# A change to a kernel

A Trainium2 kernel in Tile. Each change is traced through the code before it is run; then its result is given, and at the end why.

## The inputs

From the reference program:

~~~python
D_MODEL = 1024
BATCH = 1
SEQ = 512
DEPTH = 1
CTX_LEN = 256
GRID_W = 64
CHUNK = 64
EPS = 1e-6
A_HEADS = 8
A_DK = 128
A_DV = 128
A_CONV = 3
B_HEADS = 8
B_DK = 128
B_DV = 128
P_HEADS = 8
P_NKEYS = 128
P_EXPERTS = P_NKEYS * P_NKEYS
P_TOPK = 16
P_DQ = 128
P_BLOCK = 128
A_QKV = A_HEADS * (2 * A_DK + A_DV)
A_GATE = A_HEADS * A_DV
A_AB = 4 * A_HEADS
B_QK = B_HEADS * B_DK
B_V = B_HEADS * B_DV
MERGE_G = 2 * D_MODEL
SPLIT_IDX = (A_QKV,
             A_QKV + A_GATE,
             A_QKV + A_GATE + A_AB,
             A_QKV + A_GATE + A_AB + B_QK,
             A_QKV + A_GATE + A_AB + 3 * B_QK,
             A_QKV + A_GATE + A_AB + 3 * B_QK + B_V,
             A_QKV + A_GATE + A_AB + 3 * B_QK + 2 * B_V)
N_IN = A_QKV + A_GATE + A_AB + 3 * B_QK + 2 * B_V + MERGE_G
kernel_name = 'hybrid_gdn_hgrn2_peer_prefix_dit'
~~~

The reference program's inputs, by name, type and shape:

~~~text
x: float32 [1, 512, 1024]
c: float32 [1, 1024]
ctx: float32 [1, 256, 1024]
c_ctx: float32 [1024]
w_ada: float32 [1, 1024, 6144]
b_ada: float32 [1, 6144]
norm1_w: float32 [1, 1024]
w_in: float32 [1, 1024, 11296]
conv_w: float32 [1, 3, 3072]
a_log: float32 [1, 2, 8]
dt_bias: float32 [1, 2, 8]
gdn_norm_w: float32 [1, 128]
lb_logits: float32 [2, 1024]
hg_norm_w: float32 [1, 128]
w_pa: float32 [1, 1024, 1024]
w_pb: float32 [1, 1024, 1024]
w_o: float32 [1, 1024, 1024]
norm2_w: float32 [1, 1024]
w_query: float32 [1, 1024, 2048]
sub_keys: float32 [1, 8, 2, 128, 128]
expert_u: float32 [1, 16384, 1024]
expert_v: float32 [1, 16384, 1024]
final_norm_w: float32 [1024]
~~~

## The kernel

This version passes the check below. Parts that the changes do not touch are left out, as marked.

~~~python
import math
from itertools import chain
from contextlib import ExitStack
import concourse.bass as bass
import concourse.tile as tile
from concourse import mybir
from concourse.bass import IndirectOffsetOnAxis
F32 = mybir.dt.float32
F32R = mybir.dt.float32r
BF = mybir.dt.bfloat16
F16 = mybir.dt.float16
I32 = mybir.dt.int32
U32 = mybir.dt.uint32
AF = mybir.ActivationFunctionType
OP = mybir.AluOpType
AX = mybir.AxisListType.X
PSUM = bass.MemoryType.PSUM
DRAM = bass.MemoryType.DRAM
EPS = 1e-6
NL = 512
NCX = 256
NT = NL + NCX
D = 1024
KD = 8
NH = 8
NSEL = 128
NEG = -3.0e38
GSC = 32768.0
SEGS = ((0, 1, 16), (1, 2, 8), (2, 4, 8), (4, 8, 4), (8, 16, 1))
NCAND = sum((a1 - a0) * nb for a0, a1, nb in SEGS)
GT = 16
EG = 8
LA = 12
NS = 56
NR = 5
U0 = 7
UW = 20
GR = 0.9
UP = 3
UV = 16
UE = 2
TL = 2
GE = 1.0
F0 = 18
FH = 22
FL = 35
WS = 14
WF = 37
NFB = 10
SPB = 1
KB = 1
RB0 = 3
RW = 2
CVB = 2
E2B = 1
def program(nc, tc, A, out, dbg=None):
    V, S, G, T, Y = nc.vector, nc.scalar, nc.gpsimd, nc.tensor, nc.sync
    top = ExitStack()
    const = top.enter_context(tc.tile_pool(name="const", bufs=1))
    rings = []
    RB = [RB0]
    dram = top.enter_context(tc.tile_pool(name="dram", bufs=1, space=DRAM))
    def show(name, ap):
        if dbg is not None:
            dbg(name, ap)
    def cst(shape, name, dt=F32):
        return const.tile(shape, dt, name=name)
    def bc(ap, n):
        return ap[:, :, None].to_broadcast([ap.shape[0], ap.shape[1], n])
    def bm(ap, n):
        return ap[:, None, :].to_broadcast([ap.shape[0], n, ap.shape[1]])
    def bcast_dram(src, n, off=0):
        return bass.AP(tensor=src.tensor, offset=src.offset + off, ap=[[0, 128], [1, n]])
    def wload(src, shape, eng=None, pool=None, bufs=None):
        raw = rings[-1].tile(shape, F32, name="wraw", bufs=RW)
        Y.dma_start(raw, src)
        bufs = bufs or RB[0]
        lo = (pool or rings[-1]).tile(shape, F32R, name="wlo", bufs=bufs)
        hi = (pool or rings[-1]).tile(shape, F32R, name="whi", bufs=bufs)
        S.copy(hi, raw)
        (eng or V).tensor_tensor(lo, raw, hi.bitcast(F32), op=OP.subtract)
        return hi, lo
    def mm3(o, Lh, Ll, Rh, Rl, first, last):
        T.matmul(o, Lh, Rh, start=first, stop=False)
        T.matmul(o, Lh, Rl, start=False, stop=False)
        T.matmul(o, Ll, Rh, start=False, stop=last)
    p12 = ExitStack()
    hp = p12.enter_context(tc.tile_pool(name="hp", bufs=1))
    rings.append(p12.enter_context(tc.tile_pool(name="ring", bufs=1)))
    def hct(shape, name, dt=F32):
        return hp.tile(shape, dt, name=name)
# ... lines 92 to 112 left out
    tmp_ = tmpx.enter_context(tc.tile_pool(name="tmpc", bufs=1, side="right"))
    jp = tmp_.tile([128, 128], I32, name="jp")
    G.iota(jp, pattern=[[1, 128]], base=0, channel_multiplier=-1)
    V.tensor_scalar(ident, jp, 0.0, None, op0=OP.is_equal)
    j64 = tmp_.tile([128, 64], I32, name="j64")
    jl = tmp_.tile([128, 64], I32, name="jl")
    pl = tmp_.tile([128, 64], I32, name="pl")
# ... lines 120 to 124 left out
    V.tensor_scalar(m_st[0], j64, 0.0, None, op0=OP.is_lt)
    V.tensor_scalar(m_st[1], j64, 0.0, None, op0=OP.is_gt)
    V.tensor_scalar(m_in[0], j64, 0.0, None, op0=OP.is_ge)
    V.tensor_scalar(m_in[1], j64, 0.0, None, op0=OP.is_le)
    xr = tmp_.tile([128, 64], I32, name="xr")
    xf = tmp_.tile([128, 64], F32, name="xf")
    xg = tmp_.tile([128, 64], F32, name="xg")
    V.tensor_tensor(xr, jl, pl, op=OP.bitwise_xor)
# ... lines 133 to 141 left out
    r16 = tmp_.tile([128, 16, 16], I32, name="r16")
    o16 = tmp_.tile([128, 8, 2, 16], I32, name="o16")
    G.iota(r16, pattern=[[1, 16], [-1, 16]], base=0, channel_multiplier=0)
    G.iota(o16, pattern=[[0, 8], [1, 2], [0, 16]], base=0, channel_multiplier=0)
    V.tensor_scalar(i16, r16, 0.0, None, op0=OP.is_equal)
    V.tensor_scalar(mk1, r16, 1.0, None, op0=OP.is_equal)
# ... lines 148 to 167 left out
    V.tensor_scalar(nA, nA, -1.0, None, op0=OP.mult)
    def rsqrt(dst, src, scale=1.0, eps=EPS):
        V.tensor_scalar(dst, src, scale, eps, op0=OP.mult, op1=OP.add)
        n = 1
        for x in dst.shape[1:]:
            n *= x
        G.tensor_tensor(dst, dst, mhalf[:dst.shape[0], :n], op=OP.pow)
    oaD = dram.tile([NH, 128, NL], F32, name="oaD")
    obD = dram.tile([NH, 128, NL], F32, name="obD")
# ... lines 177 to 180 left out
    ps = p12.enter_context(tc.tile_pool(name="ps", bufs=1, space=PSUM))
    hTx = ExitStack()
    phT = hTx.enter_context(tc.tile_pool(name="phT", bufs=1))
    hTh = phT.tile([128, KD, NT], F32R, name="hTh")
    hTl = phT.tile([128, KD, NT], F32R, name="hTl")
    def bank(shape, name):
        return ps.tile(shape, F32, name=name, tag="a", bufs=3)
    def quad():
        return ps.tile([128, 4, 128], F32, name="quad", tag="s", bufs=2)
    def pj(shape, name):
        return ps.tile(shape, F32, name=name, tag="pj", bufs=3)
    def proj(g, ctx):
        hi, lo = wload(A["w_c"][g], [128, KD, 128])
        r = [pj([128, NL], "pcl"), pj([128, NCX], "pcx") if ctx else None]
        for p, sl in zip(r, (slice(0, NL), slice(NL, NT))):
            if p is not None:
                for k in range(KD):
                    mm3(p, hi[:, k], lo[:, k], hTh[:, k, sl], hTl[:, k, sl], k == 0, k == KD - 1)
                    if k % 2:
                        yield
        return r
    def mixed(*gens):
        g = [[x[0], 0, x[1], True, len(x) > 2] for x in gens]
        while any(x[3] and not x[4] for x in g):
            x = min((x for x in g if x[3]), key=lambda x: (x[1] + 1) / x[2])
            x[1] += 1
            x[3] = next(x[0], x) is not x
            yield
    def weave(*gens):
        for _ in mixed(*gens):
            pass
    pgx = ExitStack()
    pg = pgx.enter_context(tc.tile_pool(name="pg", bufs=1))
    wab = pg.tile([128, KD, 32], F32, name="wab")
    wabh = pg.tile([128, KD, 128], F32R, name="wabh")
    wabl = pg.tile([128, KD, 128], F32R, name="wabl")
    for w in (wabh, wabl):
        G.tensor_scalar(w[:, :, 32:], bm(ident[:, 32:], KD), 0.0, None, op0=OP.mult)
    with tc.tile_pool(name="p0", bufs=1) as p0:
        ss = p0.tile([128, 6], F32, name="ss")
        rs = p0.tile([128, 6], F32, name="rs")
        xts = []
        for b in range(6):
            xt = p0.tile([128, D], F32, name="xt", bufs=6)
            Y.dma_start(xt, A["x_scan"][b * 128:(b + 1) * 128] if b < 4 else A["ctx"][(b - 4) * 128:(b - 3) * 128])
            scr = p0.tile([128, D], F32, name="scr")
# ... lines 227 to 232 left out
        part = [p0.tile([128, NL], F32, name=f"part{z}") for z in range(2)]
        for k in range(KD):
            w = p0.tile([128, 4, NL], F32, name="wada", bufs=5)
# ... lines 236 to 246 left out
        ar = p0.tile([2, 3, NL], F32, name="ar")
# ... lines 248 to 260 left out
        for k in range(KD):
            for z, bs in ((0, (0, 1, 2, 3)), (1, (4, 5))):
# ... lines 263 to 267 left out
                hf = p0.tile([128, NL], F32, name="hf", bufs=4)
# ... lines 269 to 273 left out
    def nat(ap):
        return ap.rearrange("p (c r) -> p r c", r=8)
# ... lines 276 to 280 left out
    edS = hct([128, 2, 6, 8], "edS")
    def turned(t, p, steps, b0, n, x):
        sd, sb, sx = steps
        u = t[p:p + 64]
        return bass.AP(tensor=u.tensor, offset=u.offset + sd + (b0 + n - 1) * sb,
                       ap=[list(u.ap[0]), [-sd, 2], [-sb, n], [sx, x]])
    def slot(i, ctx):
        j = i // 2
        return (0, 4 + j if ctx else j) if i % 2 == 0 else (1, 5 - j if ctx else 3 - j)
    rowsD = dram.tile([16, NT], F32, name="rowsD")
    rowsE = dram.tile([16, 2, 6, 64], F32, name="rowsE")
    with pgx:
# ... lines 293 to 296 left out
        abT = pg.tile([32, NT], F32, name="abT")
# ... lines 298 to 302 left out
        ab = pg.tile([128, 6, 32], F32, name="ab")
        V.tensor_copy(ab, pt)
        show("ab", ab)
        z = pg.tile([128, 6, 16], F32, name="z")
        V.tensor_tensor(z, ab[:, :, 0:16], bm(dtb, 6), op=OP.add)
        e = pg.tile([128, 6, 16], F32, name="e")
        V.tensor_scalar(e, z, -1.0, None, op0=OP.mult)
        V.tensor_tensor(e, e, z, op=OP.min)
        S.activation(e, e, AF.Exp)
        w_ = pg.tile([128, 6, 16], F32, name="w_")
        V.tensor_scalar(w_, e, 2.0, None, op0=OP.add)
        V.reciprocal(w_, w_)
        V.tensor_mul(w_, w_, e)
        w2 = pg.tile([128, 6, 16], F32, name="w2")
        V.tensor_mul(w2, w_, w_)
        q = pg.tile([128, 6, 16], F32, name="q_")
# ... lines 319 to 321 left out
        V.scalar_tensor_tensor(q, q, 1.0, w_, op0=OP.add, op1=OP.mult)
        V.tensor_scalar(q, q, 2.0, None, op0=OP.mult)
        V.scalar_tensor_tensor(q, z, 0.0, q, op0=OP.max, op1=OP.add)
        g = pg.tile([128, 6, 16], F32, name="g")
        V.tensor_tensor(g, q, bm(nA, 6), op=OP.mult)
# ... lines 327 to 342 left out
        for d in range(2):
            pr = [quad(), quad()]
            rw = pg.tile([8, NT], F32, name="rw", bufs=2)
# ... lines 346 to 355 left out
        for b0, n in ((0, 4), (4, 2)):
            V.tensor_copy(edS[64:128, :, b0:b0 + n], turned(ed, 64, (8, 16, 1), b0, n, 8))
    order = {0: ([0, 1, 2, 3], list(range(8))), 1: ([3, 2, 1, 0], list(range(7, -1, -1)))}
    def blk(c, ctx):
        return (4 if ctx else 0) + c // 2, slice(64 * (c % 2), 64 * (c % 2) + 64), c % 2
    fillx = ExitStack()
    pf = fillx.enter_context(tc.tile_pool(name="pf", bufs=1, side="right"))
    spF = dram.tile([NH, 128, 2, NT], F32, name="spF")
    spV = dram.tile([NH, 128, NT], F32, name="spV")
    spQ = dram.tile([NH, 128, NL], F32, name="spQ")
    spG = dram.tile([NH, 128, NL], F32, name="spG")
    spM = dram.tile([16, 128, NL], F32, name="spM")
    spilled = []
    def spill(g, ctx, func, dst):
        pl, px = yield from proj(g, ctx)
        t = pf.tile([128, NT], F32, name="sp", bufs=SPB)
        S.activation(t[:, :NL], pl, func)
        if ctx:
            S.activation(t[:, NL:], px, func)
        Y.dma_start(dst, t if ctx else t[:, :NL])
        spilled.append(g)
        yield
# ... lines 378 to 384 left out
    pbg = bgx.enter_context(tc.tile_pool(name="pbg", bufs=1, side="right"))
    rowD = dram.tile([4, D], F32, name="rowD")
    def ada_rows():
        cols = pbg.tile([128, 32], F32, name="cols")
        for q_ in range(4):
            for i in range(2):
                o = (2 + q_) * D + 512 * i
                acc = pbg.tile([128, 512], F32, name="bacc", bufs=1)
                for k in range(KD):
                    w = pbg.tile([128, 512], F32, name="bw", bufs=2)
# ... lines 395 to 409 left out
        rows = pbg.tile([32, 128], F32, name="rows")
# ... lines 411 to 413 left out
    with tc.tile_pool(name="pA", bufs=1) as pA:
        gap = pA.tile([128, NT + 3], F32, name="gap")
# ... lines 416 to 418 left out
        prob = pA.tile([112, 16, 16], F32, name="prob")
        V.memset(prob, 0.0)
        WG = NT + 1
        TB = pA.tile([128, 2, 6, 128], F32, name="TB")
        G.memset(TB, 0.0)
        def diag(t, z):
            return t[64 * z:64 * z + 64, ..., 64 * z:64 * z + 64]
        H = [{} for _ in range(NH)]
        def col(b):
            return b * 128 + (1 if b >= 4 else 0)
        def head(t, h):
            return t.rearrange("p b (d h) -> p d b h", d=2)[:, :, :, h]
        def at(ap, o, *dims):
            return bass.AP(tensor=ap.tensor, offset=ap.offset + o, ap=[list(ap.ap[0])] + [list(x) for x in dims])
        def conv(dst, ci, ctx):
            pl, px = yield from proj(ci, ctx)
            cw = small["conv"][:, ci]
            w = WG if ctx else NL
            S.copy(gap[:, 1:NL + 1].rearrange("p (r c) -> p r c", r=8), nat(pl))
            if ctx:
                S.copy(gap[:, NL + 2:NT + 2], px)
            cv = pA.tile([128, WG], F32, name="cv", bufs=CVB)
            S.activation(cv[:, :w], gap[:, 1:1 + w], AF.Copy, scale=cw[:, 1:2])
            if ctx:
                for t in (0, 2):
                    V.scalar_tensor_tensor(cv, gap[:, t:t + w], cw[:, t:t + 1], cv, op0=OP.mult, op1=OP.add)
            else:
                V.scalar_tensor_tensor(cv[:, 1:w], gap[:, 1:w], cw[:, 0:1], cv[:, 1:w], op0=OP.mult, op1=OP.add)
                V.scalar_tensor_tensor(cv[:, :w - 1], gap[:, 2:w + 1], cw[:, 2:3], cv[:, :w - 1],
                                       op0=OP.mult, op1=OP.add)
            S.activation(dst, cv[:, :w], AF.Silu)
            yield
        def norms(src, n):
            pn = bank([128, 8], "pn")
            sq = pA.tile([128, WG], F32, name="sq", tag="cv", bufs=CVB)
            S.activation(sq[:, :src.shape[1]], src, AF.Square)
            for b in range(n):
                T.matmul(pn[:, b:b + 1], sq[:, col(b):col(b) + 128], ones1, start=True, stop=True)
            r = pA.tile([128, n], F32, name=f"rn{n}", bufs=2)
            rsqrt(r, pn[:, :n])
            return r
        def ksl(kt, c, ctx):
            o = (NL + 1 if ctx else 0) + 64 * c
            return kt[:, o:o + 64]
        KT = [None] * NH
        GA = [None] * NH
        scanned = [0]
        def keys(h):
            KT[h] = pA.tile([128, WG], F32, name="kt", bufs=3)
            yield from conv(KT[h], 8 + h, True)
        def prepare(h):
# ... lines 470 to 473 left out
            E_ = pA.tile([128, 2, 6, 64], F32, name="E_")
# ... lines 475 to 488 left out
            br = pA.tile([128, 3, 2, 6], F32, name="br", bufs=2)
            V.tensor_tensor(br[:, 0], head(beta, h), rnk, op=OP.mult)
            V.scalar_tensor_tensor(br[:, 1], br[:, 0], -1.0, rnk, op0=OP.mult, op1=OP.mult)
            V.scalar_tensor_tensor(br[:, 2], head(eg, h), -1.0, rnk, op0=OP.mult, op1=OP.mult)
            qk = pA.tile([128, 2, 4, 64], F32, name="qk", bufs=2)
            G.tensor_tensor(qk, E_[:, :, :4], m_in2[:, :, None, :].to_broadcast([128, 2, 4, 64]), op=OP.mult)
            G.tensor_tensor(E_, E_, br[:, 1, :, :, None].to_broadcast([128, 2, 6, 64]), op=OP.mult)
            V.tensor_tensor(E_, E_, gl_[:, None].to_broadcast([128, 2, 6, 64]), op=OP.mult)
            C_ = pA.tile([128, 12, 4, 16], F32, name="C_", tag="L", bufs=3)
            Ev = E_.rearrange("p d b (q c) -> p (d b) q c", q=4)
            G.tensor_tensor(C_, Ev, dm4[:, None].to_broadcast([128, 12, 4, 16]), op=OP.mult)
            D16 = pA.tile([128, 2, 6, 16], F32, name="D16")
            V.reduce_sum(D16.rearrange("p d b c -> p (d b) c"), C_.rearrange("p a q c -> p a c q"), axis=AX)
            dd = dram.tile([2, 6, 128, 16], F32, name="dd", bufs=2)
            Y.dma_start(dd.rearrange("d b p c -> p d b c"), D16)
            Y.dma_start(prob[0:48], dd[0].rearrange("b (z r) c -> (b z) r c", r=16))
            praw = pA.tile([112, 16, 16], F32, name="praw")
# ... lines 506 to 508 left out
            XX = pA.tile([112, 2, 16, 16], F32, name="XX")
            X = XX[:, 0]
            V.tensor_tensor(X, prob, mk1[0:112], op=OP.mult)
            V.tensor_tensor(X, X, i16[0:112], op=OP.add)
            for s in (2, 4, 8):
                n = 8 // s
                t_ = pA.tile([112, 512], F32, name="t_")
                w_ = pA.tile([112, 64], F32, name="w_")
# ... lines 517 to 529 left out
            XD = dram.tile([2, 2, 48, 256], F32, name="XD", bufs=2)
# ... lines 531 to 535 left out
            qn = pA.tile([128, NL], F32, name="qn", bufs=1)
# ... lines 537 to 544 left out
            vT = pA.tile([128, WG], F32, name="vT")
            yield from conv(vT, 16 + h, True)
            ktm = pA.tile([128, 6, 128], F32, name="ktm", bufs=2)
            vtm = pA.tile([128, 6, 128], F32, name="vtm", bufs=2)
            for src, dst in ((kt, ktm), (vT, vtm)):
                for b0, b1 in ((4, 6), (0, 4)):
# ... lines 551 to 554 left out
                    yield
            yield from mixed((levels(h, E_, XD, br), 10), (ahead(h), 14))
            H[h] = (kt, qn, rnq, br, qk, ktm, vtm, GA[h])
            yield
        def ahead(h):
            if h + 1 < NH:
                yield from keys(h + 1)
            pl, _ = yield from proj(24 + h, False)
            GA[h] = pA.tile([128, NL], F32, name="ga", bufs=2)
            S.activation(GA[h].rearrange("p (r c) -> p r c", r=8), nat(pl), AF.Silu)
            yield
        def levels(h, E_, XD, br):
            TT = []
            for w in range(2):
                t16 = pA.tile([128, 2, 6, 16], F32, name="t16", bufs=2)
                for d in range(2):
                    Y.dma_start(t16[:, d], bass.AP(tensor=XD.tensor, offset=XD.offset + (2 * w + d) * 48 * 256,
                                                   ap=[[16, 128], [2048, 6], [1, 16]]))
                full = pA.tile([128, 2, 6, 64], F32, name=f"T{w}", tag=f"T{w}", bufs=1)
                G.tensor_tensor(full.rearrange("p d b (q c) -> p (d b) q c", q=4),
                                t16.rearrange("p d b c -> p (d b) c")[:, :, None, :].to_broadcast([128, 12, 4, 16]),
                                dm4[:, None].to_broadcast([128, 12, 4, 16]), op=OP.mult)
                TT.append(full)
            Ti, Tt = TT
            for s_ in range(2):
                L = pA.tile([128, 2, 6, 64], F32, name="L", tag="L", bufs=3)
                G.tensor_tensor(L, E_, lvl2[s_][:, :, None, :].to_broadcast([128, 2, 6, 64]), op=OP.mult)
                for d in range(2):
                    w1 = bank([128, 6, 64], "w1")
                    for b in range(6):
                        for z in range(2):
                            s = slice(64 * z, 64 * z + 64)
                            T.matmul(w1[s, b], L[s, d, b], Tt[s, d, b], start=True, stop=True)
                    ws = pA.tile([128, 6, 64], F32, name="ws", bufs=2)
                    S.copy(ws, w1)
                    yield
                    z1 = bank([128, 6, 64], "z1")
                    for b in range(6):
                        for z in range(2):
                            s = slice(64 * z, 64 * z + 64)
                            T.matmul(z1[s, b], Ti[s, d, b], ws[s, b], start=True, stop=True)
                    if s_ == 0:
                        z2 = bank([128, 6, 64], "z2")
                        for b in range(6):
                            for z in range(2):
                                s = slice(64 * z, 64 * z + 64)
                                T.matmul(z2[s, b], ws[s, b], Ti[s, d, b], start=True, stop=True)
                        V.tensor_tensor(Ti[:, d], Ti[:, d], z2, op=OP.add)
                    V.tensor_tensor(Tt[:, d], Tt[:, d], z1, op=OP.add)
                    yield
            while scanned[0] < h:
                yield
            V.tensor_tensor(diag(TB, 0), Tt[0:64], br[0:64, 0, :, :, None].to_broadcast([64, 2, 6, 64]), op=OP.mult)
            for b0, n in ((0, 4), (4, 2)):
                u = turned(br[:, 0], 64, (6, 1, 0), b0, n, 64)
                V.tensor_tensor(diag(TB, 1)[:, :, b0:b0 + n], turned(Tt, 64, (384, 64, 1), b0, n, 64), u, op=OP.mult)
            yield
        def scan(h):
            kt, qn, rnq, br, qk, ktm, vtm, ga = H[h]
            qd = pA.tile([128, 2, NL], F32, name="qd")
            Y.dma_start(qd, bass.AP(tensor=rowsD.tensor, offset=rowsD.offset + h * NT,
                                    ap=[[0, 128], [8 * NT, 2], [1, NL]]))
            S.activation(qd, qd, AF.Exp)
            G.tensor_tensor(qd, qd, bm(qn, 2), op=OP.mult)
            Sx = [pA.tile([128, 8, 128], F32, name="Sx", bufs=2) for d in range(2)]
            vn = pA.tile([128, 2, 4, 128], F32, name="vn")
            prev = [None, None]
            for st in range(12):
                ctx = st < 4
                i = st if ctx else st - 4
                sd, sb = slot(i, ctx)
                more = ctx or i < 7
                q4 = quad()
                tmp = pA.tile([128, 128], F32, name="tmp", bufs=3)
                C = []
                for d in range(2):
                    c = order[d][0 if ctx else 1][i]
                    b, s, hf = blk(c, ctx)
                    C.append((b, s, hf))
                    if prev[d] is None:
                        S.copy(tmp[s], vtm[s, b])
                    else:
                        T.matmul(q4[s, 0], ksl(kt, c, ctx), prev[d], start=True, stop=True)
                        V.scalar_tensor_tensor(tmp[s], q4[s, 0], br[s, 2, d, b:b + 1], vtm[s, b],
                                               op0=OP.mult, op1=OP.add)
                T.matmul(q4[:, 1], TB[:, sd, sb], tmp, start=True, stop=True)
                if more:
                    vd = pA.tile([128, 128], F32, name="vd", bufs=3)
                    V.tensor_scalar(vd, q4[:, 1], edS[:, sd, sb, h:h + 1], None, op0=OP.mult)
                if not ctx:
                    S.copy(vn[:, sd, sb], q4[:, 1])
                for d, (b, s, hf) in enumerate(C):
                    lt = order[d][1]
                    if more:
                        T.matmul(q4[:, 2 + d], ktm[s, b], vd[s], start=True, stop=True)
                        if ctx and i < 3:
                            nxt = pA.tile([128, 128], F32, name="sc_", bufs=3)
                        else:
                            nxt = Sx[d][:, lt[0] if ctx else lt[i + 1]]
                        if prev[d] is None:
                            V.tensor_copy(nxt, q4[:, 2 + d])
                        else:
                            V.scalar_tensor_tensor(nxt, prev[d], etot[:, hf, b, 8 * d + h:8 * d + h + 1],
                                                   q4[:, 2 + d], op0=OP.mult, op1=OP.add)
                        prev[d] = nxt
                yield
            show(f"S{h}", Sx[0])
            scanned[0] += 1
            po = quad()
            for c in range(8):
                b, s, _ = blk(c, False)
                for d in range(2):
                    T.matmul(po[s, b], qd[:, d, 64 * c:64 * c + 64], Sx[d][:, c], start=(d == 0), stop=False)
                    T.matmul(po[s, b], qk[s, d, b], vn[(s, *slot(7 - c if d else c, False))],
                             start=False, stop=(d == 1))
# ... lines 670 to 678 left out
        for _ in rows_:
            pass
    bgx.close()
    with tc.tile_pool(name="pB", bufs=1) as pB:
        cmask = pB.tile([128, 12, 64], F32, name="cmask")
# ... lines 684 to 686 left out
        lbl = pB.tile([128, 2, NH], F32, name="lbl")
        Y.dma_start(lbl, A["lbc"])
        lb = pB.tile([128, NH], F32, name="lb")
        om = pB.tile([128, NH], F32, name="om")
        V.tensor_tensor(om, lbl[:, 0], lbl[:, 1], op=OP.max)
        V.tensor_tensor(lbl, lbl, bm(om, 2), op=OP.subtract)
# ... lines 693 to 697 left out
        m_bd = [pB.tile([128, 128], F32, name=f"m_bd{d}") for d in range(2)]
# ... lines 699 to 701 left out
        kz = [pB.tile([128, NL], F32, name=f"kz{d}") for d in range(2)]
        for d in range(2):
            G.memset(kz[d], 0.0)
        K = [None] * NH
        def rev(t):
            return bass.AP(tensor=t.tensor, offset=t.offset + NT - 1, ap=[list(t.ap[0]), [-1, NT]])
        def lat(t):
            return t[:, :, :NL].rearrange("p d (c x) -> p d c x", x=64)
        def prepare_b(h):
            while len(spilled) < 5 * h + 5:
                next(fill)
            kt = pB.tile([128, 2, NT], F32, name="kt_b", bufs=KB)
# ... lines 714 to 716 left out
            LF = pB.tile([128, 2, NT], F32, name="LF", tag="x", bufs=2)
# ... lines 718 to 720 left out
            bcs = pB.tile([128, 2, NT], F32, name="bcs", bufs=KB)
# ... lines 722 to 724 left out
            def pick(o, step, n, rep):
                return bass.AP(tensor=bcs.tensor, offset=bcs.offset + o,
                               ap=[pp, [step, 2], [64, n]] + ([[0, rep]] if rep else []))
            et = pB.tile([128, 2, 12], F32, name="et", bufs=2)
            S.activation(et, pick(63, NT - 63, 12, 0), AF.Exp)
            kd = pB.tile([128, 2, NT], F32, name="kd", tag="x", bufs=2)
# ... lines 731 to 735 left out
            vT = pB.tile([128, NT], F32, name="vT_b")
            Y.dma_start(vT, spV[h])
            vt = pB.tile([128, 6, 128], F32, name="vt_b", bufs=2)
            kdt = pB.tile([128, 12, 128], F32, name="kdt", bufs=2)
# ... lines 740 to 747 left out
            q = pB.tile([128, NL], F32, name="q_b")
            Y.dma_start(q, spQ[h])
            E1 = pB.tile([128, 2, NL], F32, name="E1", bufs=2)
            E2 = pB.tile([128, 2, NL], F32, name="E2", bufs=E2B)
            E3 = pB.tile([128, 2, NL], F32, name="E3", bufs=2)
# ... lines 753 to 762 left out
        def scan_b(h):
            vt, kdt, et, E1, E2, E3 = K[h]
            scs, Sxs = [], []
            for d in range(2):
# ... lines 767 to 775 left out
                sc_ = pB.tile([128, 4, 128], F32, name="sc_b", bufs=3)
                V.tensor_tensor(sc_, pq.rearrange("p b z x -> p b (z x)"), bm(m_bd[d], 4), op=OP.mult)
                scs.append(sc_)
                Sxs.append(pB.tile([128, 8, 128], F32, name="Sx_b", bufs=3))
                yield
            G.tensor_tensor(scs[0], scs[0], scs[1], op=OP.add)
            prev = [None, None]
            for st in range(11):
                ctx = st < 4
                i = st if ctx else st - 4
                for d in range(2):
                    lt = order[d][1]
                    c = order[d][0][i] if ctx else lt[i]
                    b, s, _ = blk(c, ctx)
                    if st % 2 == 0 and d == 0:
                        q4 = quad()
                    pu = q4[:, 2 * (st % 2) + d]
                    T.matmul(pu, kdt[s, 6 * d + b], vt[s, b], start=True, stop=True)
                    if ctx and i < 3:
                        nxt = pB.tile([128, 128], F32, name="sd_", bufs=4)
                    else:
                        nxt = Sxs[d][:, lt[0] if ctx else lt[i + 1]]
                    if prev[d] is None:
                        S.copy(nxt, pu)
                    else:
                        j = (8 if ctx else 0) + c
                        V.scalar_tensor_tensor(nxt, prev[d], et[:, d, j:j + 1], pu, op0=OP.mult, op1=OP.add)
                    prev[d] = nxt
                yield
            gb = pB.tile([128, NL], F32, name="gb")
# ... lines 806 to 820 left out
        for _ in fill:
# ... lines 822 to 825 left out
    pm = pmx.enter_context(tc.tile_pool(name="pm", bufs=1, side="right"))
    mTh = pm.tile([128, KD, NL], F32R, name="mTh")
    mTl = pm.tile([128, KD, NL], F32R, name="mTl")
    wox = ExitStack()
    pW = wox.enter_context(tc.tile_pool(name="pW", bufs=1, side="right"))
    def wo_half(n, pool):
        return [wload(A["w_o"][n, kp], [128, 2, 512], pool=pool, bufs=4) for kp in range(4)]
    with tc.tile_pool(name="pM", bufs=1) as pM:
        mTf = pM.tile([128, KD, NL], F32, name="mTf")
        for z, (nm, src, w) in enumerate((("a", oaD, "w_pa"), ("b", obD, "w_pb"))):
            ol = pM.tile([128, KD, NL], F32R, name="ol", bufs=2)
            oh = pM.tile([128, KD, NL], F32R, name="oh", bufs=2)
            for k in range(KD):
                of = pM.tile([128, NL], F32, name="of", bufs=2)
# ... lines 840 to 845 left out
            for g in range(4):
                sg = []
                for j in range(2):
                    t = pM.tile([128, NL], F32, name="sg", bufs=4)
                    r = pM.tile([128, NL], F32, name="sgr", bufs=1)
# ... lines 851 to 873 left out
    rings.append(top.enter_context(tc.tile_pool(name="ring2", bufs=1)))
    show("mT", mTh)
    NG = 128
    ND = NL - NG
    NTG = ND // GT
    x1D = dram.tile([4, 128, D], F32, name="x1D")
    GD = dram.tile([128, NTG, 128, GT], F32, name="GD")
    pt_ = top.enter_context(tc.tile_pool(name="ptT", bufs=1))
    tTh = pt_.tile([128, KD, NL], F32R, name="tTh")
    tTl = pt_.tile([128, KD, NL], F32R, name="tTl")
    ttk = pt_.tile([128, D], F32, name="ttk")
    g2b = pt_.tile([128, D], F32, name="g2b")
    afD = dram.tile([NS, 128, ND], F32, name="afD")
    afs = {}
    kept = [None]
    psU = top.enter_context(tc.tile_pool(name="psU", bufs=2, space=PSUM))
    def side_u(e):
        Uh, Ul = wload(A["u_t"][e], [128, KD, 128], eng=G if e < NS + LA and (e % UP or e < UV) else V)
        p = psU.tile([128, ND], F32, name="pS")
        for k in range(KD):
            mm3(p, Uh[:, k], Ul[:, k], tTh[:, k, NG:], tTl[:, k, NG:], k == 0, k == KD - 1)
        if e < NS:
            af = pt_.tile([128, ND], F32, name="afx", bufs=2)
            S.activation(af, p, AF.Gelu)
            Y.dma_start(afD[e], af)
        else:
            afs[e] = kept[0].tile([128, ND], F32, name="af", bufs=LA + 1)
            S.activation(afs[e], p, AF.Gelu)
    with tc.tile_pool(name="pN", bufs=1) as pN, tc.tile_pool(name="ps2", bufs=1, space=PSUM) as ps2:
        g1b = pN.tile([128, D], F32, name="g1b")
        s2b = pN.tile([128, D], F32, name="s2b")
        w2b = pN.tile([128, D], F32, name="w2b")
        n2b = pN.tile([128, D], F32, name="n2b", tag="x1", bufs=3)
# ... lines 907 to 910 left out
        V.scalar_tensor_tensor(w2b, w2b, 1.0, n2b, op0=OP.add, op1=OP.mult)
        ss = pN.tile([128, 4], F32, name="ss2")
        rs = pN.tile([128, 4], F32, name="rs2")
        X1 = [None] * 4
        def outp(b, n):
            if n == 0:
                X1[b] = pN.tile([128, D], F32, name="x1", bufs=3)
                Y.dma_start(X1[b], A["x"][b * 128:(b + 1) * 128])
            t = slice(b * 128, b * 128 + 128)
            p = ps2.tile([128, NL], F32, name="po2", tag="c", bufs=4)
# ... lines 921 to 924 left out
            tm = pN.tile([128, NL], F32, name="tm", bufs=1)
            V.tensor_mul(tm, p, g1b[:, ns])
            V.tensor_add(X1[b][:, ns], X1[b][:, ns], tm)
        def norm2(b):
# ... lines 929 to 931 left out
            tt = ttk if b == 0 else pN.tile([128, D], F32, name="tt", bufs=2)
            S.activation(tt, x1, AF.Square, accum_out=ss[:, b:b + 1])
            rsqrt(rs[:, b:b + 1], ss[:, b:b + 1], 1.0 / D)
            for k in (0, 4):
# ... lines 936 to 938 left out
                pt2 = ps2.tile([128, 4, 128], F32, name="ptt", tag="b", bufs=2)
# ... lines 940 to 952 left out
    rt = top.enter_context(tc.tile_pool(name="rt", bufs=1))
    gates = [rt.tile([128, NH, 16], F32, name=f"gate{b}") for b in range(4)]
    eidx = rt.tile([128, NSEL], I32, name="eidx")
    iot = rt.tile([128, 128], F32, name="iot")
    G.iota(iot, pattern=[[1, 128]], base=0, channel_multiplier=0, allow_small_or_imprecise_dtypes=True)
    with tc.tile_pool(name="pE", bufs=1) as pE, tc.tile_pool(name="ps4", bufs=1, space=PSUM) as ps4:
        nacc = [0]
        def accbank(shape, name, i=None):
            if i is None:
                i = nacc[0] % 6
                nacc[0] += 1
            return ps4.tile(shape, F32, name=name, tag=f"acc{i}", bufs=1)
        kept[0] = pE
        gs = pE.tile([128, NSEL], F32, name="gs")
        ga_ = pE.tile([128, NSEL], F32, name="gact")
        gacc = pE.tile([128, D], F32, name="gacc")
        scr = pE.tile([128, D], BF, name="gscr")
        def row(name):
            return pE.tile([128, D], F32, name=name, tag="gr", bufs=NR)
        held = [None]
        ng = [0]
        def paced(i):
            if held[0] is not None:
                tc.add_manual_dep(i.ins, held[0].ins.name,
                                  mybir.DependencyInfo(mybir.DependencyClass.NoSync, mybir.DependencyReason.DATA),
                                  reason="paced gathers")
# ... lines 979 to 993 left out
        def gathers(lim):
            while ng[0] < min(lim, 2 * NSEL):
                gather(ng[0])
                ng[0] += 1
        with tc.tile_pool(name="pR", bufs=1, side="right") as pR:
            io8 = pR.tile([128, 128, 8], F16, name="io8")
            G.iota(io8, pattern=[[1, 128], [0, 8]], base=0, channel_multiplier=0, allow_small_or_imprecise_dtypes=True)
            tv = [pR.tile([128, 16, 16], F32, name=f"tv{b}") for b in range(4)]
            ti = [pR.tile([128, 16, 16], U32, name=f"ti{b}") for b in range(4)]
            for g in range(8):
# ... lines 1004 to 1011 left out
                sk = pR.tile([128, 2, 128], F32, name="sk", bufs=2)
                Y.dma_start(sk, A["skT"][:, 2 * g:2 * g + 2])
                for j in range(2):
                    hc = 2 * g + j
                    qT_ = pR.tile([128, NL], F32, name="qT_", bufs=2)
# ... lines 1017 to 1020 left out
                    for b in range(4):
                        v, ix = tv[b][:, hc], ti[b][:, hc]
                        s2 = pR.tile([128, 128], F32, name="s2", bufs=2)
# ... lines 1024 to 1028 left out
            def routing(b):
                tf = pR.tile([128, 16, 16], F32, name="tf", bufs=1)
# ... lines 1031 to 1033 left out
                cand = pR.tile([128, NH, NCAND], F32, name="cand", bufs=2)
# ... lines 1035 to 1041 left out
                top_s = pR.tile([128, NH, 16], F32, name="top_s", bufs=2)
                pos = pR.tile([128, NH, 16], U32, name="pos", bufs=2)
                for h in range(NH):
                    c2 = pR.tile([128, NCAND], F32, name="c2", bufs=2)
# ... lines 1046 to 1052 left out
                p3 = pR.tile([128, 128], U32, name="p3")
                p2 = pR.tile([128, 128], U32, name="p2")
                V.tensor_single_scalar(p3, pf, 3, op=OP.logical_shift_right)
                V.tensor_single_scalar(p2, pf, 2, op=OP.logical_shift_right)
                fa = pR.tile([128, 128], F32, name="fa", bufs=2)
                fb = pR.tile([128, 128], F32, name="fb", bufs=2)
                fs_ = pR.tile([128, 128], F32, name="fs_")
# ... lines 1060 to 1069 left out
                ef = pR.tile([128, 2, 128], F32, name="ef", bufs=2)
                for i, f in ((0, fa), (1, fb)):
                    for z in range(2):
                        eq = pR.tile([128, 64, 16], F32, name="eq", tag="oh", bufs=4)
# ... lines 1074 to 1083 left out
                sm = pR.tile([128, NH, 1], F32, name="sm", bufs=2)
# ... lines 1085 to 1094 left out
                sel = pR.tile([128, 2, 128], F16, name="sel", bufs=2)
                ghl = pR.tile([128, 2, 128], F16, name="ghl", bufs=2)
# ... lines 1097 to 1099 left out
                def over(ap, ts):
                    return ap[:, :, None, ts].to_broadcast([128, 2, 128, 8])
                def twice(ap):
                    return ap[:, None].to_broadcast([128, 2, 128, 8])
                for tg in range(128 // GT):
                    st = pR.tile([128, 128, GT], F32, name="gst", bufs=2)
                    for t8 in range(0, GT, 8):
                        ts = slice(tg * GT + t8, tg * GT + t8 + 8)
                        oh1 = pR.tile([128, 2, 128, 8], F16, name="oh1", tag="oh", bufs=4)
                        oh2 = pR.tile([128, 2, 128, 8], F16, name="oh2", tag="oh", bufs=4)
# ... lines 1110 to 1122 left out
            def us():
                for e in range(UE, NS + LA):
                    side_u(e)
                    if started[0]:
                        started[0] += 1
                        gathers(int((started[0] - 1) * GR))
                    yield
# ... lines 1130 to 1137 left out
        pX = tc.tile_pool(name="pX", bufs=1, side="right")
        with pX as pX:
# ... lines 1140 to 1142 left out
            for i in range(128):
# ... lines 1144 to 1146 left out
                elif i + LA < 128:
                    n = (e + LA) % 128
                    afs[n] = pE.tile([128, ND], F32, name="af", bufs=LA + 1)
                    Y.dma_start(afs[n], afD[n])
                if e % EG == 0:
                    gr = pX.tile([128, NTG, EG, GT], F32, name="gread", bufs=2)
                    Y.dma_start(gr, GD[:, :, e:e + EG, :])
                af = afs.pop(e)
                ag = pE.tile([128, ND], F32, name="ag", bufs=2)
                G.tensor_tensor(ag.rearrange("p (g t) -> p g t", t=GT), af.rearrange("p (g t) -> p g t", t=GT),
                                gr[:, :, e % EG, :], op=OP.mult)
                ah = pE.tile([128, ND], F32R, name="ah", bufs=2)
                al = pE.tile([128, ND], F32R, name="al", bufs=2)
# ... lines 1160 to 1176 left out
            fnb = pX.tile([128, D], F32, name="fnb")
            Y.dma_start(fnb, bcast_dram(A["fnw"], D))
            fs = pX.tile([128, 4, 2], F32, name="fs")
            fr = pX.tile([128, 4], F32, name="fr")
# ... lines 1181 to 1195 left out
def finish(nc, pool, quad, rsqrt, po, rq, scale, ident, nw, gate, dst, permute, bc):
    V, S, T = nc.vector, nc.scalar, nc.tensor
    ssq = pool.tile([128, 4], F32, name="ssq", bufs=2)
    s = pool.tile([128, 4], F32, name="s_fin", bufs=2)
    for b in range(4):
        scr = pool.tile([128, 128], F32, name="scr_f", bufs=2)
        S.activation(scr, po[:, b], AF.Square, accum_out=ssq[:, b:b + 1])
    if rq is not None:
        V.tensor_scalar(s, rq, scale, None, op0=OP.mult)
        V.tensor_mul(ssq, ssq, s)
        V.tensor_mul(ssq, ssq, s)
        rsqrt(ssq, ssq, 1.0 / 128)
        V.tensor_mul(s, s, ssq)
    else:
        rsqrt(s, ssq, scale * scale / 128)
        V.tensor_scalar(s, s, scale, None, op0=OP.mult)
    on = pool.tile([128, 4, 128], F32, name="on", tag="on", bufs=1)
    V.tensor_tensor(on, po, bc(s, 128), op=OP.mult)
    pt = quad()
    for b in range(4):
        T.transpose(pt[:, b], on[:, b], ident)
    oT = pool.tile([128, NL], F32, name="oT", tag="on", bufs=1)
    src = pt.rearrange("p a b -> p (a b)")
    if permute:
        V.scalar_tensor_tensor(oT.rearrange("p (r c) -> p c r", r=8), src.rearrange("p (c r) -> p c r", r=8), nw,
                               gate.rearrange("p (c r) -> p c r", r=8), op0=OP.mult, op1=OP.mult)
    else:
        V.scalar_tensor_tensor(oT, src, nw, gate, op0=OP.mult, op1=OP.mult)
    nc.sync.dma_start(dst, oT)
# ... lines 1225 to 1227 left out
    x, ctx = f(I["x"])[0], f(I["ctx"])[0]
# ... lines 1229 to 1263 left out
def kernel(**inputs):
# ... lines 1265 to 1269 left out
    A = {k: nc.dram_tensor("in_" + k, v.shape, mybir.dt.from_np(v.dtype), kind="ExternalInput").ap()
         for k, v in arrays.items()}
    out = nc.dram_tensor("out_0_dram", (NL, D), F32, kind="ExternalOutput").ap()
# ... lines 1273 to 1277 left out
~~~

## The check

Each version is built for the chip and then run in the instruction-level simulator with its race detector on. The run must end, and the outputs must be finite and agree with the reference within bounds. A version can fail by a data race, a semaphore race, a deadlock, NaN or inf, wrong values, a read of memory that it has not written, or a refusal by the build. The simulator fills memory that was never written with NaN and refuses most reads of bytes that still belong to an earlier tile. Tile gives a tile its slot at its first write; tiles of one tag take their slots in the order in which the code first writes them, while other ready work may be reordered; a deadlock over slots is found when the kernel is built.

## Change 1, to the kernel above

~~~diff
--- before.py
+++ after.py
@@ -430,7 +430,7 @@
             return t.rearrange("p b (d h) -> p d b h", d=2)[:, :, :, h]
         def at(ap, o, *dims):
             return bass.AP(tensor=ap.tensor, offset=ap.offset + o, ap=[list(ap.ap[0])] + [list(x) for x in dims])
-        def conv(dst, ci, ctx):
+        def conv(dst, ci, ctx, turn=False):
             pl, px = yield from proj(ci, ctx)
             cw = small["conv"][:, ci]
             w = WG if ctx else NL
@@ -446,7 +446,13 @@
                 V.scalar_tensor_tensor(cv[:, 1:w], gap[:, 1:w], cw[:, 0:1], cv[:, 1:w], op0=OP.mult, op1=OP.add)
                 V.scalar_tensor_tensor(cv[:, :w - 1], gap[:, 2:w + 1], cw[:, 2:3], cv[:, :w - 1],
                                        op0=OP.mult, op1=OP.add)
-            S.activation(dst, cv[:, :w], AF.Silu)
+            if turn:
+                for o, n in ((0, 4), (NL + 1, 2)):
+                    S.activation(at(dst, o, (128, n), (1, 64)), at(cv, o, (128, n), (1, 64)), AF.Silu)
+                    S.activation(at(dst, o + 64, (128, n), (1, 64)),
+                                 at(cv, o + 128 * n - 64, (-128, n), (1, 64)), AF.Silu)
+            else:
+                S.activation(dst, cv[:, :w], AF.Silu)
             yield
         def norms(src, n):
             pn = bank([128, 8], "pn")
@@ -490,6 +496,10 @@
             V.tensor_tensor(br[:, 0], head(beta, h), rnk, op=OP.mult)
             V.scalar_tensor_tensor(br[:, 1], br[:, 0], -1.0, rnk, op0=OP.mult, op1=OP.mult)
             V.scalar_tensor_tensor(br[:, 2], head(eg, h), -1.0, rnk, op0=OP.mult, op1=OP.mult)
+            brS = pA.tile([128, 2, 6], F32, name="brS", bufs=2)
+            V.tensor_copy(brS[0:64], br[0:64, 2])
+            for b0, n in ((0, 4), (4, 2)):
+                V.tensor_copy(brS[64:128, :, b0:b0 + n, None], turned(br[:, 2], 64, (6, 1, 0), b0, n, 1))
             qk = pA.tile([128, 2, 4, 64], F32, name="qk", bufs=2)
             G.tensor_tensor(qk, E_[:, :, :4], m_in2[:, :, None, :].to_broadcast([128, 2, 4, 64]), op=OP.mult)
             G.tensor_tensor(E_, E_, br[:, 1, :, :, None].to_broadcast([128, 2, 6, 64]), op=OP.mult)
@@ -543,7 +553,7 @@
             V.tensor_tensor(qk, qk, gq_[:, None].to_broadcast([128, 2, 4, 64]), op=OP.mult)
             yield
             vT = pA.tile([128, WG], F32, name="vT")
-            yield from conv(vT, 16 + h, True)
+            yield from conv(vT, 16 + h, True, turn=True)
             ktm = pA.tile([128, 6, 128], F32, name="ktm", bufs=2)
             vtm = pA.tile([128, 6, 128], F32, name="vtm", bufs=2)
             for src, dst in ((kt, ktm), (vT, vtm)):
@@ -554,7 +564,7 @@
                     S.copy(dst[:, b0:b1], pk[:, :b1 - b0])
                     yield
             yield from mixed((levels(h, E_, XD, br), 10), (ahead(h), 14))
-            H[h] = (kt, qn, rnq, br, qk, ktm, vtm, GA[h])
+            H[h] = (kt, qn, rnq, brS, qk, ktm, vtm, GA[h])
             yield
         def ahead(h):
             if h + 1 < NH:
@@ -610,7 +620,7 @@
                 V.tensor_tensor(diag(TB, 1)[:, :, b0:b0 + n], turned(Tt, 64, (384, 64, 1), b0, n, 64), u, op=OP.mult)
             yield
         def scan(h):
-            kt, qn, rnq, br, qk, ktm, vtm, ga = H[h]
+            kt, qn, rnq, brS, qk, ktm, vtm, ga = H[h]
             qd = pA.tile([128, 2, NL], F32, name="qd")
             Y.dma_start(qd, bass.AP(tensor=rowsD.tensor, offset=rowsD.offset + h * NT,
                                     ap=[[0, 128], [8 * NT, 2], [1, NL]]))
@@ -619,54 +629,61 @@
             Sx = [pA.tile([128, 8, 128], F32, name="Sx", bufs=2) for d in range(2)]
             vn = pA.tile([128, 2, 4, 128], F32, name="vn")
             prev = [None, None]
+            pair = [quad(), quad()]
             for st in range(12):
                 ctx = st < 4
                 i = st if ctx else st - 4
                 sd, sb = slot(i, ctx)
                 more = ctx or i < 7
-                q4 = quad()
-                tmp = pA.tile([128, 128], F32, name="tmp", bufs=3)
+                here, other = pair[st % 2], pair[1 - st % 2]
                 C = []
                 for d in range(2):
                     c = order[d][0 if ctx else 1][i]
                     b, s, hf = blk(c, ctx)
                     C.append((b, s, hf))
-                    if prev[d] is None:
-                        S.copy(tmp[s], vtm[s, b])
-                    else:
-                        T.matmul(q4[s, 0], ksl(kt, c, ctx), prev[d], start=True, stop=True)
-                        V.scalar_tensor_tensor(tmp[s], q4[s, 0], br[s, 2, d, b:b + 1], vtm[s, b],
-                                               op0=OP.mult, op1=OP.add)
-                T.matmul(q4[:, 1], TB[:, sd, sb], tmp, start=True, stop=True)
+                    if prev[d] is not None:
+                        T.matmul(here[s, 0], ksl(kt, c, ctx), prev[d], start=True, stop=True)
+                if prev[0] is None:
+                    tmp = vtm[:, sb]
+                else:
+                    tmp = pA.tile([128, 128], F32, name="tmp", bufs=3)
+                    V.scalar_tensor_tensor(tmp, here[:, 0], brS[:, sd, sb:sb + 1], vtm[:, sb],
+                                           op0=OP.mult, op1=OP.add)
+                T.matmul(here[:, 1], TB[:, sd, sb], tmp, start=True, stop=True)
                 if more:
                     vd = pA.tile([128, 128], F32, name="vd", bufs=3)
-                    V.tensor_scalar(vd, q4[:, 1], edS[:, sd, sb, h:h + 1], None, op0=OP.mult)
+                    V.tensor_scalar(vd, here[:, 1], edS[:, sd, sb, h:h + 1], None, op0=OP.mult)
                 if not ctx:
-                    S.copy(vn[:, sd, sb], q4[:, 1])
-                for d, (b, s, hf) in enumerate(C):
-                    lt = order[d][1]
-                    if more:
-                        T.matmul(q4[:, 2 + d], ktm[s, b], vd[s], start=True, stop=True)
+                    S.copy(vn[:, sd, sb], here[:, 1])
+                if more:
+                    po_ = [here[:, 2], other[:, 3]]
+                    for d, (b, s, hf) in enumerate(C):
+                        T.matmul(po_[d], ktm[s, b], vd[s], start=True, stop=True)
+                    for d, (b, s, hf) in enumerate(C):
+                        lt = order[d][1]
                         if ctx and i < 3:
-                            nxt = pA.tile([128, 128], F32, name="sc_", bufs=3)
+                            nxt = pA.tile([128, 128], F32, name="sc_", bufs=4)
                         else:
                             nxt = Sx[d][:, lt[0] if ctx else lt[i + 1]]
                         if prev[d] is None:
-                            V.tensor_copy(nxt, q4[:, 2 + d])
+                            V.tensor_copy(nxt, po_[d])
                         else:
                             V.scalar_tensor_tensor(nxt, prev[d], etot[:, hf, b, 8 * d + h:8 * d + h + 1],
-                                                   q4[:, 2 + d], op0=OP.mult, op1=OP.add)
+                                                   po_[d], op0=OP.mult, op1=OP.add)
                         prev[d] = nxt
                 yield
             show(f"S{h}", Sx[0])
             scanned[0] += 1
             po = quad()
-            for c in range(8):
+            turns = [(2 * b + z, d) for b in range(4) for d in range(2) for z in range(2)]
+            for c, d in turns:
                 b, s, _ = blk(c, False)
-                for d in range(2):
-                    T.matmul(po[s, b], qd[:, d, 64 * c:64 * c + 64], Sx[d][:, c], start=(d == 0), stop=False)
-                    T.matmul(po[s, b], qk[s, d, b], vn[(s, *slot(7 - c if d else c, False))],
-                             start=False, stop=(d == 1))
+                T.matmul(po[s, b], qd[:, d, 64 * c:64 * c + 64], Sx[d][:, c], start=(c < 2 and d == 0), stop=False,
+                         skip_group_check=True)
+            for c, d in turns:
+                b, s, _ = blk(c, False)
+                T.matmul(po[s, b], qk[s, d, b], vn[(s, *slot(7 - c if d else c, False))],
+                         start=False, stop=(c > 5 and d == 1), skip_group_check=True)
             yield
             finish(nc, pA, quad, rsqrt, po, rnq, 128 ** -0.5, ident, small["gnw"], ga, oaD[h], False, bc)
             yield
@@ -780,28 +797,33 @@
                 yield
             G.tensor_tensor(scs[0], scs[0], scs[1], op=OP.add)
             prev = [None, None]
-            for st in range(11):
-                ctx = st < 4
-                i = st if ctx else st - 4
-                for d in range(2):
+            for s0, s1 in ((0, 4), (4, 8), (8, 11)):
+                pu = [quad(), quad()]
+                cs = []
+                for st in range(s0, s1):
+                    ctx = st < 4
+                    for d in range(2):
+                        c = order[d][0][st] if ctx else order[d][1][st - 4]
+                        b, s, _ = blk(c, ctx)
+                        cs.append((st, d, c, ctx))
+                        T.matmul(pu[d][:, st - s0], kdt[s, 6 * d + b], vt[s, b], start=True, stop=True)
+                yield
+                for st, d, c, ctx in cs:
+                    i = st if ctx else st - 4
                     lt = order[d][1]
-                    c = order[d][0][i] if ctx else lt[i]
-                    b, s, _ = blk(c, ctx)
-                    if st % 2 == 0 and d == 0:
-                        q4 = quad()
-                    pu = q4[:, 2 * (st % 2) + d]
-                    T.matmul(pu, kdt[s, 6 * d + b], vt[s, b], start=True, stop=True)
                     if ctx and i < 3:
                         nxt = pB.tile([128, 128], F32, name="sd_", bufs=4)
                     else:
                         nxt = Sxs[d][:, lt[0] if ctx else lt[i + 1]]
                     if prev[d] is None:
-                        S.copy(nxt, pu)
+                        S.copy(nxt, pu[d][:, st - s0])
                     else:
                         j = (8 if ctx else 0) + c
-                        V.scalar_tensor_tensor(nxt, prev[d], et[:, d, j:j + 1], pu, op0=OP.mult, op1=OP.add)
+                        V.scalar_tensor_tensor(nxt, prev[d], et[:, d, j:j + 1], pu[d][:, st - s0],
+                                               op0=OP.mult, op1=OP.add)
                     prev[d] = nxt
-                yield
+                    if d:
+                        yield
             gb = pB.tile([128, NL], F32, name="gb")
             Y.dma_start(gb, spG[h])
             po = bank([128, 4, 128], "po")
~~~

### Trace

1. The diff, hunk by hunk.
- `conv`: new `turn` path, four Silu activations through `at` on `dst` and `cv`.
- `prepare`: new SBUF tile `brS` [128,2,6], bufs 2, three VectorE copies from `br[:, 2]`.
- `vT` is now filled with `turn=True`.
- `H[h]` and the unpack in `scan` carry `brS` in place of `br`.
- `scan` loop: `pair` of two `quad()` tiles (PSUM tag "s", bufs 2) held for 12 steps; one full-width `tmp` op; `po_ = [here[:, 2], other[:, 3]]`; `sc_` bufs 3 to 4.
- `po`: matmuls reordered, new start/stop flags, `skip_group_check=True`.
- `scan_b`: matmuls batched into `pu`, two quads per group.

2. `turn` indices. `at` keeps dim 0 and steps elements inside a row of WG = 769.
- o=0, n=4: the first op copies columns 128j..128j+63. The second writes `dst` 64+128j from `cv` 448-128j, so 448, 320, 192, 64.
- o=513, n=2: the first op covers 513 and 641. The second writes 577 and 705 from 705 and 577; the highest index is 768, inside the row.
- With ctx true, `cv` is written over all `w` = 769 columns, so the sources are defined.
- Result: upper half of latent block b holds the upper half of block 3-b; ctx blocks 4 and 5 swap uppers.

3. Is an unwritten column of `vT` read? The old op wrote all 769 columns; the new ops skip column 512. The transposes of `vT` are left out. The printed `col(b)` gives blocks 0..511 and 513..768, which avoid 512; no printed line reads `vT[:, 512]`.

4. Does `vtm[:, sb]` hold what the old code read?
- i=0, ctx: `slot` = (0,4). d=0 has c=0, b=4, lower. d=1 has c=3, b=5, upper. Turned `vtm[64:,4]` is the old upper of block 5. Match.
- i=1, ctx: slot (1,5). d=0 has c=1, b=4, upper; d=1 has c=2, b=5, lower. `vtm[:64,5]` is block 5 lower, `vtm[64:,5]` is old block 4 upper. Match.
- Latent i=0: slot (0,0); d=1 has c=7, b=3, upper; turned upper of 0 is 3.
- Latent i=7: slot (1,0); d=0 has c=7, b=3 upper; d=1 has c=0, b=0 lower. Match.
No other printed line in `pA` reads `vtm`.

5. `brS`. `turned(br[:, 2], 64, (6,1,0), b0, n, 1)` starts at 6+(b0+n-1) with steps -6 and -1, so `brS[64:, d, b0+j] = br[64:, 2, 1-d, b0+n-1-j]`, shape [64,2,n,1], equal to the output shape. At even i (sd=0) the upper half belongs to d=1 and the mirrored block; at odd i (sd=1) the lower belongs to d=1, block sb, and the upper to d=0, mirrored. Both agree with the old `br[s, 2, d, b]`. All 128×12 elements are written after `br[:, 2]` is. Input and output start in the same quadrant. Two bufs cover head h in `scan` and h+1 in `prepare`.

6. The new `tmp` op has one PSUM input, `here[:, 0]`, and `vtm` and scalar `brS` both from partition 0. `here[:, 0]` is written on both halves, because c and its mirror have opposite parity. At st=0, `tmp = vtm[:, 4]` feeds the matmul directly, an fp32 SBUF operand. Nothing unwritten is read.

7. Slots of tag "s". `pair[0]` is first written at st=0 by `here[:, 1]`, `pair[1]` at st=0 by `other[:, 3]`. Both are held until the loop ends; st=11 has `more` false, writes `pair[1]` and `S.copy(vn...)` reads it. `po = quad()` is written afterwards and waits only on those readers; `finish` takes `pt` in the other slot. Could a woven `quad()` land between? The printed parts of `prepare` use `bank` and `pj`; its other lines are left out. The printed lines show no cycle.

8. Bank use in the loop. The d=0 and d=1 state matmuls take partitions 0..63 and 64..127 as contraction rows, so they are different row tiles. The Trainium skill, "PSUM — Partial Sum Buffer", warns that two row tiles of one tiling mode writing one bank × quadrant collide. They now write `here[:, 2]` and `other[:, 3]`, two live tiles, hence two banks. At st+1 the banks swap. `here[s, 0]` for d needs `prev[d]`, produced by a VectorE read of `po_[d]`. For d=0 at st+1 the target bank is old `other`, which VectorE reads at column 3 for d=1: two engines on one tile, and Tile orders same-bank pairs within a tile. The row-tile write `other[:, 3]` of st against the full-row `here[s, 0]` of st+1 is covered by that same wait, since the VectorE read depends on the write. Every matmul here has start and stop, so no group is left open.

9. `sc_`: six tiles in steps 0..2, each read one step later; at most four live, bufs 4. Growth is 512 bytes plus 128 for `brS`; at st=0 one `tmp` fewer. The total cannot be formed.

10. `po` flags. `turns` begins (0,0), (1,0), (0,1), (1,1), (2,0), (3,0). Start is set on (0,0), partitions 0..63, and (1,0), partitions 64..127. By the same skill page, each clears the bits of the whole bank on its two quadrants; later matmuls overwrite where clear and add where set. So (0,1) adds onto block 0, (2,0) finds block 1 clear and overwrites, (2,1) adds. The second loop adds all `qk` terms onto set bits. Each region gets four terms, as before. Columns are disjoint per b, which that idiom requires.

11. Row tiles in the second `po` loop: z=0 uses rows 0..63 into partitions 0..63, z=1 rows 64..127 into 64..127. Same bank, different quadrants, as in `w1[s, b]` of `levels`. `vn` indices are unchanged, and all eight slots are written at st 4..11.

12. `scan_b`. Group (0,4), d=0: c = 0,1,2,3, so `s` alternates lower, upper, lower, upper, and all four write `pu[0][:, 0..3]` on 128 partitions of one bank. TensorE order is st0 d0 (rows 0..63, bank A), st0 d1 (c=3, rows 64..127, bank B), st1 d0 (rows 64..127, bank A), st1 d1 (rows 0..63, bank B). Is bank A written by two row tiles with nothing between? No other engine touches `pu` until after the `yield`. The old code read each `pu` before the next matmul into `q4`, and that serialisation is removed. Between st0 d0 and st1 d0 stands only st0 d1, on the same row tile as st1 d0. The Trainium skill, "TensorE: Matmul & The Clock Gate", states matmuls start and end in program order, and that concurrency is between distinct row groups. st1 d0 follows st0 d1 on its rows, and st0 d1 ends no earlier than st0 d0. That argues against overlap, yet no semaphore orders the pair, and Tile gives two TensorE instructions queue order only, which it declares insufficient across row tiles.

13. Remaining `scan_b`: columns `st - s0` run 0..3, 0..3, 0..2; each group's quads free once the chain reads them; `sd_` and `et` indices are unchanged.

14. Weighing. Values, slots and flags close. The open item is step 12: `pu[d][:, 0]` and `pu[d][:, 1]`, same bank and quadrants, different row tiles, no wait. Only the intervening same-row matmul `T.matmul(pu[d][:, st - s0], ...)` of the other d stands between. The collision warning applies to exactly this unsynchronised pair, on every head, so the forecast is a PSUM bank conflict, with a pass the alternative if queue order through that matmul suffices.

Verdict before the run: it fails with a data race (chance of passing: 42 in 100).

### Result

The version failed with a data race.

~~~text
PsumBankConflict: PSUM bank conflict (core 0): PE WRITE(quad_8234) and the earlier PE WRITE(quad_8234) both use PSUM bank 4, partitions 0-31, and nothing orders them: the earlier instruction is PE instruction #4702 and engine PE is only synchronized with PE instructions through #4694. PSUM collision: two Tensor Engine matmuls from different row tiles (stationary operands at SBUF partitions 0 and 64, tiling mode 64x128) write the same PSUM bank quadrant (partitions 0-127 and 0-127) without ordering. The PE array runs different row tiles of one tiling mode concurrently; on trn2 this is NRT error 1004 (PSUM_COLLISION) at 4 or more fp32 columns per matmul and silently wrong sums at 1-2 columns.
Prior Instruction I-8236 :  PE Matmult wait:S[Activation_49]>=557 out=[dt.float32@quad_8234_set:[[512, 128], [1, 128]]] in=[dt.float32@vt_b_8114_set+512:[[768, 64], [1, 128]], dt.float32@kdt_8115_set+512:[[1536, 64], [1, 128]]] start_tensor_calc=True stop_tensor_calc=True tile_size=(64, 128) tile_position=(0, 0) 
Current Instruction I-8238 :  PE Matmult out=[dt.float32@quad_8234_set+128:[[512, 128], [1, 128]]] in=[dt.float32@vt_b_8114_set+49664:[[768, 64], [1, 128]], dt.float32@kdt_8115_set+98816:[[1536, 64], [1, 128]]] start_tensor_calc=True stop_tensor_calc=True tile_size=(64, 128) tile_position=(64, 0) 
~~~

## Trying a fix

Step 12 found this: I-8236 is st0 d0 (rows from 0, column 0), I-8238 st1 d0 (rows from 64, `+128`), both in `quad_8234`, PE synchronized only through #4694. One row tile per bank is needed; `c % 2` supplies it, since each `st` has both parities.

~~~diff
--- before.py
+++ after.py
@@ -807,5 +807,5 @@
                         b, s, _ = blk(c, ctx)
                         cs.append((st, d, c, ctx))
-                        T.matmul(pu[d][:, st - s0], kdt[s, 6 * d + b], vt[s, b], start=True, stop=True)
+                        T.matmul(pu[c % 2][:, st - s0], kdt[s, 6 * d + b], vt[s, b], start=True, stop=True)
                 yield
                 for st, d, c, ctx in cs:
@@ -817,8 +817,8 @@
                         nxt = Sxs[d][:, lt[0] if ctx else lt[i + 1]]
                     if prev[d] is None:
-                        S.copy(nxt, pu[d][:, st - s0])
+                        S.copy(nxt, pu[c % 2][:, st - s0])
                     else:
                         j = (8 if ctx else 0) + c
-                        V.scalar_tensor_tensor(nxt, prev[d], et[:, d, j:j + 1], pu[d][:, st - s0],
+                        V.scalar_tensor_tensor(nxt, prev[d], et[:, d, j:j + 1], pu[c % 2][:, st - s0],
                                                op0=OP.mult, op1=OP.add)
                     prev[d] = nxt
~~~

Rows 0..63 now write only `pu[0]`, rows 64..127 only `pu[1]`, and each column is still written once and read by its own chain. When a slot is reused, its first write waits for the readers, which waited for the earlier matmuls. Batching, tile count and space stay. Both banks are now held until step `s1 - 1`, a small slot risk. Wrong values hidden behind the first stop remain possible, but the index arithmetic closes. Chance of passing: 90 in 100.

The patched version passed the check.

The run confirms the cure in the simulator (the patched version was not run on a chip). Batching stays and no wait is added. "One row tile per bank is needed" is too strong: a wait between the two writers would also do. In "Both banks are now held until step `s1 - 1`" the hold is not new: in the failing version too, each bank was read last at that step. No other printed place needs mending.

## Why change 1 failed

The Trainium skill, "PSUM — Partial Sum Buffer", and the message give the rule: different row tiles of one tiling mode may not write one quadrant of one bank at once, and software must synchronise them; disjoint columns do not help. Before the change a ScalarE or VectorE read of `pu` stood between consecutive matmuls, and Tile orders two engines on one bank.

A chip may be harmed too (not run): at 128 columns, error 1004 if the writes overlap.

The trace in hindsight. Step 12 decided it. Its doubt, repeated in step 14, whether the matmul of the other d orders the pair, is settled for the checker: it does not. Step 8 gives d=0 partitions 0..63 and d=1 64..127, which holds for even `st` only; at odd `st` they change places. The banks swap with them, so state matmuls on rows 0..63 always write `pair[0]` and those on rows 64..127 `pair[1]`. That protects `scan` where `scan_b` failed. Step 7 says of `pair` "Both are held until the loop ends", which is true of `pair[1]` only: at `st` 11 `more` is false and `other` is not used, so `pair[0]` is last used at `st` 10.

The patched version differs from the failing one only in `scan_b`, so its pass covers the turned `vT`, `brS`, `pair` and the `po` flags together; no run tested them one by one. Steps 3 and 7 rested on left-out lines of `prepare` and said so.

To carry over. When matmuls on operands of fewer than 128 rows are batched into shared PSUM tiles and the reads between them move away, list for each tile the start partition of every writer's operands. Within a quadrant, a bank should take one row tile only among matmuls of one tiling mode, unless a wait or an explicit drain separates the writers.
